# A change to a kernel

A Trainium2 kernel in raw Bass. Each change is traced through the code before it is run; then its result is given, and at the end why.

## The inputs

From the reference program:

~~~python
D_MODEL = 1024
BATCH = 1
SEQ = 256
DEPTH = 1
HEAD_DIM = 64
BRANCH_WIDTH = D_MODEL // 2
N_BRANCHES = 4
N_HEADS = BRANCH_WIDTH // HEAD_DIM
SSM_HEADS = N_HEADS
SSM_GROUPS = 2
SSM_STATE = 128
SSM_CONV = 4
SSM_CHUNK = 256
SSM_BC = SSM_GROUPS * SSM_STATE
SSM_CONV_DIM = BRANCH_WIDTH + 2 * SSM_BC
MOBA_BLOCK = 256
MOBA_TOPK = 3
MOBA_Q_CHUNK = 64
FOX_Q_BLOCK = 128
SWA_WINDOW = 128
SWA_KV_HEADS = 2
REL_BUCKETS = 32
REL_MAX_EXACT = REL_BUCKETS // 2
REL_MAX_DISTANCE = 1024
N_BIAS_HEADS = 2 * N_HEADS
D_FF = 256 * math.ceil(8 * D_MODEL / 3 / 256)
NORM_EPS = 1e-6
SPLIT_SIZES = (
    BRANCH_WIDTH,
    SSM_CONV_DIM,
    SSM_HEADS,
    3 * BRANCH_WIDTH,
    3 * BRANCH_WIDTH,
    N_HEADS,
    BRANCH_WIDTH,
    2 * SWA_KV_HEADS * HEAD_DIM,
    N_BRANCHES * D_MODEL,
)
D_IN_PROJ = sum(SPLIT_SIZES)
SPLIT_POINTS = [int(v) for v in np.cumsum(SPLIT_SIZES)[:-1]]
DEPTH_2 = 2
N_MIXERS = 2
HG_HEADS = 8
HG_DK = D_MODEL // HG_HEADS
HG_CHUNK = 64
def setup_inputs(seed=0):
    out = dict(first_inputs(seed))
    for name, value in second_inputs(seed + 1).items():
        if name != "x":
            out[name + "_2"] = value
    return out
def setup_inputs(seed=0):
    import zlib
    import numpy as np
    out = dict(_drawn_inputs(seed))
    spreads = {}
    factors = {'conv_b': 3.041,
     'sinks': 2.7,
     'norm_mix_2': 2.747,
     'norm_ffn_2': 3.103,
     'norm_final_2': 8.113,
     'hgrn_lb_2': 7.265,
     'hgrn_norm_2': 4.163,
     'lru_conv_b_2': 8.106,
     'lru_ba_2': 64.0,
     'lru_bx_2': 60.647}
    for name, (base, spread) in spreads.items():
        noise = np.random.default_rng([zlib.crc32(name.encode()), seed]).standard_normal(out[name].shape)
        drawn = base * np.exp(spread * noise) if base else spread * noise
        out[name] = jnp.asarray(drawn.astype(out[name].dtype))
    for name, factor in factors.items():
        out[name] = (out[name] * factor).astype(out[name].dtype)
    return out
~~~

## The kernel

This version passes the check below. Parts that the changes do not touch are left out, as marked.

~~~python
import math
from contextlib import ExitStack
import numpy as np
import concourse.bass as bass
from concourse import mybir
f32 = mybir.dt.float32
f32r = mybir.dt.float32r
i32 = mybir.dt.int32
ACT = mybir.ActivationFunctionType
ALU = mybir.AluOpType
D = 1024
FF = 2816
# ... lines 13 to 42 left out
    def wait_ge(self, sem, value):
        if self.passed.get(sem.name, 0) < value:
            self.passed[sem.name] = value
            self.engine.wait_ge(sem, value)
# ... lines 47 to 54 left out
def build(nc, a):
    V, A, G, T, S = nc.vector, nc.scalar, nc.gpsimd, nc.tensor, nc.sync
    vq, aq, gq, tq, sq = Waits(V), Waits(A), Waits(G), Waits(T), Waits(S)
    with ExitStack() as root:
        def sem(name):
            return root.enter_context(nc.semaphore(name))
# ... lines 61 to 72 left out
        vec = sbuf(root, "vec", [128, 128])
# ... lines 74 to 76 left out
        banks = [root.enter_context(nc.psum_tensor(f"bank{i}", [128, 512], f32)) for i in range(8)]
# ... lines 78 to 118 left out
        uc = sbuf(lr, "uc", [128, 8, 256])
        ch = sbuf(lr, "ch", [128, 8, 256], f32r)
        cl = sbuf(lr, "cl", [128, 8, 256], f32r)
        rg = sbuf(lr, "rg", [128, 8, 256])
        ig = sbuf(lr, "ig", [128, 8, 256])
        aT = sbuf(lr, "aT", [128, 8, 256])
        th = sbuf(lr, "th", [128, 8, 256])
# ... lines 126 to 141 left out
        cst = ring[:, 0, 0, 0:40].rearrange("p (i n) -> p i n", n=8)
        l0, l1, lam = vec[:, 104:112], vec[:, 112:120], vec[:, 96:104]
# ... lines 144 to 156 left out
        unit_at = {}
# ... lines 158 to 160 left out
        def cols(key, w, n0, n, kc=8, k0=0):
            unit(key, [(0, n, w[k0 * 128:(k0 + kc) * 128, n0:n0 + n].rearrange("(c p) n -> p c n", p=128))], kc, n)
# ... lines 163 to 196 left out
        for j in range(2):
            cols(("d", j), w_in, 4624 + j * 256, 256)
        unit(("dk",), [(64 * j, 64, w_in[:, 5136 + (j // 2) * 64:5200 + (j // 2) * 64].rearrange("(c p) n -> p c n", p=128))
                       for j in range(4)], 8, 256)
        cols(("dv",), w_in, 5264, 128)
# ... lines 202 to 209 left out
        for j in range(4):
            cols(("hf", j), hw, 1024 + j * 256, 256)
            cols(("hq", j), hw, j * 256, 256)
# ... lines 213 to 217 left out
        ffn_units(1, fi[0], 0, fi[0], FF, fo[0])
        lw = a["lru_w_in_2"][0]
        def lru_gate_unit(h):
            blocks = slice(2 * h, 2 * h + 2)
            unit(("lg", h), [(256 * i, 256, a[name][0, blocks].rearrange("b (c p) n -> p (b c) n", p=128))
                             for i, name in enumerate(("lru_wx_2", "lru_wa_2"))], 4, 512)
        for j in range(4):
            cols(("lu", j), lw, 1024 + 256 * j, 256)
# ... lines 226 to 233 stand in the diff
        NU = len(units)
        raw_value, loads = [], [0] * NS
        for j, (pieces, _, _) in enumerate(units):
            loads[j % NS] += 16 * len(pieces)
            raw_value.append(loads[j % NS])
        starts = [unit_at[k] for k in (("g", 0, 0), ("hf", 0), ("g", 1, 0), ("lu", 0), ("g", 2, 0))] + [NU]
        def on_pool(j, h):
# ... lines 241 to 250 left out
        s_full = [sem(f"bank_full{b}") for b in range(8)]
# ... lines 252 to 259 left out
        s_arg, s_exp, s_vec = sem("exp_argument_set"), sem("exp_set"), sem("vec_done")
# ... lines 261 to 272 left out
        s_pad, s_uch, s_ucl = sem("pad_set"), sem("ch_set"), sem("cl_set")
        s_ax, s_aa, s_ti, s_tr, s_root, s_scan = (sem(n) for n in ("input_gate_set", "decay_set", "gated_input_set", "factor_set", "root_set", "scanned"))
        s_gel, s_gy, s_hs = sem("gelu_set"), sem("gated_set"), sem("lru_out_set")
# ... lines 276 to 278 left out
        def turn(key, b, fills=1):
            fills_of[b] += fills
            turns[key] = (b, evacuations[b], fills_of[b])
            evacuations[b] += 1
            return b
        def free(key):
            b, n, _ = turns[key]
            return s_evac[b], n
        def full(*key):
            b, _, n = turns[key]
            return s_full[b], n
        def evac(*key):
            b, n, _ = turns[key]
            return s_evac[b], n + 1
        def bank_of(*key):
            return banks[turns[key][0]]
        used = {}
# ... lines 296 to 332 left out
        def hi_set(j, h):
            return s_hi[j % NS][h], j // NS + 1
        def lo_set(j, h):
            return s_lo[j % NS][h], j // NS + 1
# ... lines 337 to 358 left out
        def evacuated(*key):
            return s_evac[turns[key][0]]
        def halves_of(by_token):
            return [[(s, i) if by_token else (i, s) for i in range(2)] for s in range(2)]
        def tensor_program():
            rotation, rot_banks, side = [0], [[0, 1, 2]], [0]
            def next_bank():
                rotation[0] += 1
                return rot_banks[0][(rotation[0] - 1) % len(rot_banks[0])]
            def still(out, j, m, xh, xl, ks, hi, lo, i0=0, first=True, last=True):
                wh, wl = whole(whi, j), whole(wlo, j)
# ... lines 370 to 385 left out
            def moving(out, j, t, xh, xl, ks, c0, n, hi, lo, first=True, last=True):
                wh, wl = whole(whi, j), whole(wlo, j)
                r, c = slice(128 * t, 128 * t + 128), slice(c0, c0 + n)
                half_k = units[j][1] // 2
                for i, k in enumerate(ks):
                    tq.wait_ge(*hi_set(j, i // half_k))
                    tq.wait_ge(*hi(k))
                    T.matmul(out, xh[:, k, r], wh[:, i, c], start=first and i == 0, stop=False)
                for i, k in enumerate(ks):
                    tq.wait_ge(*lo_set(j, i // half_k))
                    T.matmul(out, xh[:, k, r], wl[:, i, c], start=False, stop=False)
                for i, k in enumerate(ks):
                    tq.wait_ge(*lo(k))
# ... lines 399 to 402 left out
            def project_columns(key, e, tiles=2):
                j = unit_at[key]
                b = turn(("col", *key), next_bank())
                tq.wait_ge(*free(("col", *key)))
                for m in range(2):
                    t = still(banks[b][:, 256 * m:256 * m + 256], j, m, hh, hl, range(8), *of_norm(e))
                t.then_inc(s_full[b], 1)
                used[j, 0] = used[j, 1] = full("col", *key)
            def project_tokens(key, e, between=None):
                bs = [turn(("tok", *key, 0), next_bank()), turn(("tok", *key, 1), next_bank(), 2)]
                for part in range(2):
                    j = unit_at[(*key, part)]
                    for t in range(2):
                        if part == 0:
                            tq.wait_ge(*free(("tok", *key, t)))
                        tok = moving(banks[bs[t]][:, :], j, t, hh, hl, range(4 * part, 4 * part + 4), 0, 512, *of_norm(e),
                                     first=part == 0, last=part == 1)
                        if t == 1 or part == 1:
                            tok.then_inc(s_full[bs[t]], 1)
                    b, _, n = turns["tok", *key, 1]
                    used[j, 0] = used[j, 1] = (s_full[b], n - 1 + part)
                    if between is not None:
                        between(part)
            def transposes(c, e):
                for n in range(2):
                    b = turn(("tr", e, 2 * c + n), 4 + 2 * n + c)
                    for k in range(2):
                        for t in range(2):
                            col = 512 * c + 256 * n + 128 * k
                            tq.wait_ge(*hn_set(e, 2 * c + t))
                            tq.wait_ge(*free(("tr", e, 2 * c + n)))
                            tok = T.transpose(banks[b][:, 256 * k + 128 * t:256 * k + 128 * t + 128], hn[:, t, col:col + 128], ident[:, :])
                    tok.then_inc(s_full[b], 1)
            def project_pair(keys, e):
                js = [unit_at[key] for key in keys]
                bs = [turn(("col", *key), next_bank(), 2) for key in keys]
                for part in range(2):
                    for i, j in enumerate(js):
                        for m in range(2):
                            if part == 0:
                                tq.wait_ge(*free(("col", *keys[i])))
                            tok = still(banks[bs[i]][:, 256 * m:256 * m + 256], j, m, hh, hl, range(4 * part, 4 * part + 4),
                                        *of_norm(e), i0=4 * part, first=part == m == 0, last=part == m == 1)
                        tok.then_inc(s_full[bs[i]], 1)
                        used[j, part] = (s_full[bs[i]], turns["col", *keys[i]][2] - 1 + part)
                        if part == 1 and i == 0:
                            turn(("fac", e), 4)
                            tq.wait_ge(s_diag, SPREAD[e] + 2)
                            tq.wait_ge(*free(("fac", e)))
                            for t in range(2):
                                tok = T.matmul(banks[4][:, 128 * t:128 * t + 128], diag[:, t, :], ident[:, :], start=True, stop=True)
# ... lines 454 to 460 stand in the diff
                    for t, c in halves[s]:
                        b, name = 4 + 2 * t + c, ("add", e, t, c)
                        if n == 0:
                            turn(name, b, n_units if b == 7 else 1)
                            tq.wait_ge(*free(name))
                        tok = moving(banks[b][:, :], j, t, xh, xl, [2 * n, 2 * n + 1], 512 * c, 512, hi, lo,
                                     first=n == 0, last=n == n_units - 1)
                        if b == 7 or n == n_units - 1:
# ... lines 469 to 484 stand in the diff
                for t, c in halves[1]:
                    turn(("sq", e, t, c), 4 + 2 * t + c, 0)
            for t in range(2):
                for c in range(2):
                    turn(("sq", 0, t, c), 4 + 2 * t + c, 0)
            for t in range(2):
                for c in range(2):
                    b = turn(("tr", 0, 2 * t + c), 4 + 2 * t + c)
                    tq.wait_ge(*hn_set(0, 2 * t + c))
                    tq.wait_ge(s_diag, t + 1)
                    tq.wait_ge(*free(("tr", 0, 2 * t + c)))
# ... lines 496 to 498 left out
                    tok.then_inc(s_full[b], 1)
            project_columns(("xbc", 0), 0)
            turn(("vec",), 6)
            tq.wait_ge(s_small, 256)
            tq.wait_ge(*const("ident"))
            tq.wait_ge(*free(("vec",)))
            T.transpose(banks[6][:, 0:120], vrows, ident[0:120, 0:120]).then_inc(s_full[6], 1)
            turn(("u",), 7)
            tq.wait_ge(*free(("u",)))
            T.matmul(banks[7][0:16, 0:384], rb[:, 0:16], rb[:, 16:400], start=True, stop=True).then_inc(s_full[7], 1)
            for j in range(1, 4):
                project_columns(("xbc", j), 0)
            j = unit_at["dtf",]
            b = turn(("dtf",), next_bank())
            tq.wait_ge(*free(("dtf",)))
            for t in range(2):
                tok = moving(banks[b][:, 16 * t:16 * t + 16], j, t, hh, hl, range(8), 0, 16, *of_norm(0))
            tok.then_inc(s_full[b], 1)
# ... lines 517 to 520 left out
            for tt in range(2):
                b = turn(("xst", tt), 4 + tt)
                tq.wait_ge(*free(("xst", tt)))
# ... lines 524 to 526 left out
                tok.then_inc(s_full[b], 1)
            for g in range(2):
# ... lines 529 to 531 left out
                tq.wait_ge(*free(("cb", g)))
                T.matmul(banks[b][:, 0:256], bt[:, 0:128], ct[:, 0:256], start=True, stop=True)
                T.matmul(banks[b][:, 256:384], bt[:, 128:256], ct[:, 128:256], start=True, stop=True).then_inc(s_full[b], 1)
# ... lines 535 to 537 left out
            tq.wait_ge(*free(("nac",)))
            T.matmul(banks[4][:, 0:8], tri[:, 0, 0:128], aa[:, 0, :], start=True, stop=True)
            T.matmul(banks[4][:, 8:16], tri[:, 0, 128:256], aa[:, 0, :], start=True, stop=False)
            T.matmul(banks[4][:, 8:16], tri[:, 1, 128:256], aa[:, 1, :], start=False, stop=True).then_inc(s_full[4], 1)
            project_tokens(("cv",), 0)
            def mamba_decay(h):
# ... lines 544 to 546 left out
                tq.wait_ge(*free(("dec", h)))
# ... lines 548 to 550 left out
                T.matmul(banks[b][:, 256:384], ident[:, :], negu[:, :], start=False, stop=True).then_inc(s_full[b], 1)
# ... lines 552 to 675 left out
            def level(j, i):
# ... lines 677 to 684 left out
                tq.wait_ge(*free(("lev", j, i)))
# ... lines 686 to 693 left out
                tok.then_inc(s_full[b], 1)
# ... lines 695 to 697 left out
            def outputs(g2):
                for tt in range(2):
# ... lines 700 to 706 left out
                    tq.wait_ge(*free(("oo", g2, tt)))
                    for i in range(4):
                        hd = 4 * g2 + i
                        vs, out = slice(128 * hd, 128 * hd + 128), banks[b][:, 128 * i:128 * i + 128]
# ... lines 711 to 713 left out
                    tok.then_inc(s_full[b], 1)
            def turn_outputs(cs):
                for c in cs:
                    b = turn(("tr", 4, c), c % 2)
                    tq.wait_ge(*free(("tr", 4, c)))
# ... lines 719 to 723 left out
                    tok.then_inc(s_full[b], 1)
# ... lines 725 to 731 left out
                for name in ("hv", "hg"):
                    project_tokens((name, g2), 3, lambda part: levels(name, g2, part))
                if g2 == 0:
                    levels("rest", 0)
                    outputs(0)
            turn_outputs((0, 1))
            levels("rest", 1)
# ... lines 739 to 775 stand in the diff
            def split(j, h):
                if j >= NU or (j, h) in done:
                    return
                done.add((j, h))
                aq.wait_ge(s_raw[j % NS][h], raw_value[j])
                if j >= NS:
                    aq.wait_ge(*used[j - NS, h])
# ... lines 783 to 787 left out
            def use(key, ahead=NS - 1):
                split_to(unit_at[key] + ahead)
            def columns(key, dst, func, scale=1.0):
                use(key)
                b = bank_of("col", *key)
                aq.wait_ge(*full("col", *key))
                A.activation(dst, two(b[:, :]), func, scale=scale).then_inc(evacuated("col", *key), 1)
            def tokens(key, dst, func, scale=(1.0, 1.0)):
                use((*key, 0))
                use((*key, 1))
                for t in range(2):
                    aq.wait_ge(*full("tok", *key, t))
                    A.activation(dst[:, t, :], bank_of("tok", *key, t)[:, :], func, scale=scale[t]).then_inc(evacuated("tok", *key, t), 1)
            def square(e, t, c):
                aq.wait_ge(*free(("sq", e, t, c)))
                A.activation(bank_of("sq", e, t, c)[:, :], x[:, t, 512 * c:512 * c + 512], ACT.Square, scale=1.0 / 32,
                             accum_out=st[:, 2 * t + c:2 * t + c + 1]).then_inc(evacuated("sq", e, t, c), 1)
            def turned(c, e):
                for n in range(2):
                    q = 2 * c + n
                    aq.wait_ge(*full("tr", e, q))
                    A.activation(hh[:, 2 * q:2 * q + 2, :], two(bank_of("tr", e, q)[:, :]), ACT.Copy).then_inc(s_hh, 1)
            def project_pair(keys, e, bc, evacs):
# ... lines 811 to 815 left out
                A.activation(bc[:, :], banks[4][:, 0:256], ACT.Copy).then_inc(evacuated("fac", e), 1)
# ... lines 817 to 820 left out
            def add_product(key, n_units, e, by_token=False, before_last=None, again=None):
                for n in range(n_units):
                    use((*key, n), min(2, n_units - 1 - n))
                if before_last is not None:
                    before_last()
                for s in range(2):
                    if s == 1:
                        j = unit_at[(*key, n_units - 1)]
                        split_to(j + 1)
                        split(j + 2, 0)
                        if e != 8:
                            turned(0, e)
                    for t, c in halves_of(by_token)[s]:
                        square(e, t, c)
                    if again is not None:
                        for t in range(2):
                            y = again[:, t, :]
                            aq.wait_ge(s_y1, 2 * s + t + 1)
                            A.activation(y, y, ACT.Square, scale=1.0 / 32,
                                         accum_out=st[:, 16 + 2 * t + s:17 + 2 * t + s]).then_inc(s_y2, 1)
# ... lines 841 to 851 left out
            def conv_first(dst, src, c, w0, b0, ready, first_set):
                aq.wait_ge(*ready)
                A.activation(dst, src[:, c, 0:256], ACT.Identity, scale=vec[:, w0 + c:w0 + c + 1],
                             bias=vec[:, b0 + c:b0 + c + 1]).then_inc(first_set, 1)
# ... lines 856 to 938 left out
            def attention(n, fills, rest):
                slot = ATT[n][5]
                def exponents(h):
                    s = h % 2
                    lg, pr = ring[:, 0, s, :], ring[:, 1, s, :]
# ... lines 944 to 986 left out
            for c in range(4):
                sl = slice(2 * c, 2 * c + 2)
# ... lines 989 to 1008 left out
            def f_of(j):
                sl = slice(2 * j, 2 * j + 2)
                aq.wait_ge(*evac("col", "hf", j))
                A.activation(kT[:, sl, :], fT[:, sl, :], ACT.Sigmoid, scale=-1.0)
                A.activation(fT[:, sl, :], fT[:, sl, :], ACT.Sigmoid).then_inc(s_fsig, 1)
# ... lines 1014 to 1017 left out
            def levels(*key):
                for j, i in LEVEL.get(key, []):
                    if i == 8:
                        aq.wait_ge(*full("lev", j, 8))
                        A.activation(S01[:, 2 * j:2 * j + 2, :], bank_of("lev", j, 8)[:, 0:256].rearrange("p (h t) -> p h t", h=2),
                                     ACT.Copy).then_inc(evacuated("lev", j, 8), 1)
            def tokens_of(name, g2):
                factors = (factor(3, 0), factor(3, 1))
                sl = slice(512 * g2, 512 * g2 + 512)
# ... lines 1027 to 1029 left out
                for t in range(2):
                    key = ("tok", name, g2, t)
                    aq.wait_ge(*full(*key))
                    if name == "hv":
                        A.activation(vt[:, t, sl], bank_of(*key)[:, :], ACT.Copy, scale=factors[t]).then_inc(evacuated(*key), 1)
                    else:
                        A.activation(sgt[:, t, sl], bank_of(*key)[:, :], ACT.Silu, scale=factors[t]).then_inc(evacuated(*key), 1)
            def outputs(g2):
                for tt in range(2):
                    aq.wait_ge(*full("oo", g2, tt))
                    for i in range(4):
                        t = A.activation(hn[:, tt, 512 * g2 + 128 * i:512 * g2 + 128 * i + 128], bank_of("oo", g2, tt)[:, 128 * i:128 * i + 128],
                                         ACT.Square, accum_out=mstat[:, 8 * tt + 4 * g2 + i:8 * tt + 4 * g2 + i + 1])
                    t.then_inc(s_osq, 1)
            def turn_outputs(cs):
                for c in cs:
                    aq.wait_ge(*full("tr", 4, c))
                    aq.wait_ge(*used[unit_at["hg", 1, 1], 1])
                    A.activation(hh[:, 2 * c:2 * c + 2, :], two(bank_of("tr", 4, c)[:, :]), ACT.Copy).then_inc(s_hh, 1)
# ... lines 1049 to 1063 left out
            levels("rest", 1)
            outputs(1)
            add_product(("ho",), 4, 5, before_last=lambda: turn_outputs((2, 3)))
            feed_forward(1, 5, 6)
            def conv_start(j):
                for c in (2 * j, 2 * j + 1):
                    conv_first(uc[:, c, :], up, c, 40, 72, evac("col", "lu", j), s_conv0)
            def conv_round(j):
# ... lines 1072 to 1125 stand in the diff
            done = set()
            own = own_v
            def split(j, h):
                if j >= NU or (j, h) in done:
                    return
                done.add((j, h))
                if on_pool(j, h):
                    return
                vq.wait_ge(*hi_set(j, h))
# ... lines 1135 to 1139 left out
            def use(key, ahead=NS - 1):
                split_to(unit_at[key] + ahead)
            def by_row(e, t, c, row):
                h = slice(512 * c, 512 * c + 512)
                V.tensor_tensor(hn[:, t, h], x[:, t, h], wrow[:, row % 2, h], ALU.mult).then_inc(s_hn, 1)
            def mean_of(name, e, t, c):
                col = 2 * t
                vq.wait_ge(*evac("sq", e, t, c))
                V.tensor_scalar(name, st[:, col:col + 1], st[:, col + 1:col + 2], EPS, ALU.add, ALU.add).then_inc(s_var, 1)
            def turned(c, e):
                for n in range(2):
                    q = 2 * c + n
                    sl = slice(2 * q, 2 * q + 2)
                    vq.wait_ge(*hh_set(e, 2 * q))
                    V.tensor_tensor(hl[:, sl, :], two(bank_of("tr", e, q)[:, :]), hh[:, sl, :].bitcast(f32),
                                    ALU.subtract).then_inc(evacuated("tr", e, q), 1)
# ... lines 1156 to 1169 left out
            def scaled(dst, key, e, bc):
                vq.wait_ge(*full("col", *key))
                vq.wait_ge(*evac("fac", e))
                V.tensor_tensor(dst, two(bank_of("col", *key)[:, :]), bc[:, :].rearrange("p (o t) -> p o t", o=1).broadcast_to([128, 2, 256]),
                                ALU.mult).then_inc(evacuated("col", *key), 1)
            def add_product(key, n_units, e, ef=None, by_token=False, before_last=None, again=None):
# ... lines 1176 to 1179 left out
                for s in range(2):
# ... lines 1181 to 1187 left out
                    for t, c in halves_of(by_token)[s]:
                        b, xc = bank_of("add", e, t, c), x[:, t, 512 * c:512 * c + 512]
                        vq.wait_ge(*full("add", e, t, c))
                        if ef is None:
                            V.tensor_tensor(xc, xc, b[:, :], ALU.add).then_inc(evacuated("add", e, t, c), 1)
                        else:
                            V.scalar_tensor_tensor(xc, b[:, :], factor(ef, t), xc, ALU.mult, ALU.add).then_inc(evacuated("add", e, t, c), 1)
# ... lines 1195 to 1215 left out
                    elif s == 1:
# ... lines 1217 to 1219 left out
                        for t in range(2):
# ... lines 1221 to 1225 left out
                            V.tensor_scalar(f, f, f1[t], EPS, ALU.mult, ALU.add).then_inc(s_var, 1)
# ... lines 1227 to 1235 left out
            for t in range(2):
                if t == 1:
                    split_to(0)
                for c in range(2):
                    h = (slice(0, 128), slice(4 * c, 4 * c + 4), slice(128 * t, 128 * t + 128))
                    vq.wait_ge(s_hh, 2 * t + c + 1)
                    V.tensor_tensor(hl[h], bank_of("tr", 0, 2 * t + c)[:, :].rearrange("p (k t) -> p k t", k=4), hh[h].bitcast(f32),
                                    ALU.subtract).then_inc(evacuated("tr", 0, 2 * t + c), 1)
            def conv_taps(dst, src, c, w0, n):
# ... lines 1245 to 1248 left out
                V.scalar_tensor_tensor(dst, src[:, c, 3:259], vec[:, w0 + 24 + c:w0 + 25 + c], dst, ALU.mult, ALU.add).then_inc(s_conv, 1)
# ... lines 1250 to 1257 left out
            V.tensor_tensor(y0, bank_of("dtf")[:, 0:32].rearrange("p (t n) -> p t n", n=16), bias16, ALU.add).then_inc(evacuated("dtf"), 1)
# ... lines 1259 to 1262 left out
            def softplus(y, tmp, y_set, n):
# ... lines 1264 to 1267 left out
                vq.wait_ge(*own.mark(V.tensor_scalar(z, e, 2.0, None, ALU.add)))
# ... lines 1269 to 1272 left out
                for k in (15, 13, 11, 9, 7, 5, 3):
                    vq.wait_ge(*own.mark(V.scalar_tensor_tensor(p, p, 1.0 / k, q, ALU.add, ALU.mult)))
                vq.wait_ge(*own.mark(V.scalar_tensor_tensor(p, p, 1.0, z, ALU.add, ALU.mult)))
                vq.wait_ge(*own.mark(V.tensor_scalar(e, y, 0.0, None, ALU.max)))
                return own.mark(V.scalar_tensor_tensor(e, p, 2.0, e, ALU.mult, ALU.add))
            vq.wait_ge(*evac("vec"))
            m = own.mark(V.tensor_tensor(cst[:, 0, :], l0, l1, ALU.max))
            vq.wait_ge(*m)
            V.tensor_tensor(cst[:, 1, :], l0, cst[:, 0, :], ALU.subtract)
            V.tensor_tensor(cst[:, 2, :], l1, cst[:, 0, :], ALU.subtract).then_inc(s_arg, 1)
            vq.wait_ge(s_exp, 1)
            vq.wait_ge(*own.mark(V.tensor_tensor(cst[:, 0, :], cst[:, 1, :], cst[:, 2, :], ALU.add)))
            vq.wait_ge(*own.mark(V.reciprocal(cst[:, 0, :], cst[:, 0, :])))
            V.tensor_tensor(l0, cst[:, 1, :], cst[:, 0, :], ALU.mult)
            vq.wait_ge(*own.mark(V.tensor_tensor(l1, cst[:, 2, :], cst[:, 0, :], ALU.mult)))
# ... lines 1288 to 1295 stand in the diff
            vq.wait_ge(*sp_set)
            V.tensor_tensor(aa, dtf[:, 1, :, 0:8], am[:, 0, 0:1, :].broadcast_to([128, 2, 8]), ALU.mult).then_inc(s_a, 1)
            for j in range(4):
                use(("c", j))
            for tt in range(2):
                vq.wait_ge(*evac("xst", tt))
                V.tensor_tensor(xdt[:, tt, :].rearrange("p (h d) -> p h d", d=64), xst[:, tt, :].rearrange("p (h d) -> p h d", d=64),
                                dtf[:, 1, tt, 0:8].rearrange("p (h o) -> p h o", o=1).broadcast_to([128, 8, 64]), ALU.mult).then_inc(s_xdt, 1)
            vq.wait_ge(*full("nac"))
            V.tensor_scalar(nac, banks[4][:, 0:16].rearrange("p (t n) -> p t n", n=8), -1.0, None, ALU.mult).then_inc(evacuated("nac"), 1)
# ... lines 1306 to 1310 left out
            for h in range(8):
# ... lines 1312 to 1317 left out
                if h >= 2:
                    b, _, last = turns["y", 1]
                    vq.wait_ge(s_full[b], last - 8 + h - 1)
# ... lines 1321 to 1330 left out
            for tt in range(2):
                vq.wait_ge(*own_ym)
                vq.wait_ge(*full("y", 1))
                V.tensor_tensor(ym[:, tt, :], ym[:, tt, :], banks[6 + tt][:, :], ALU.add).then_inc(evacuated("y", tt), 1)
# ... lines 1335 to 1337 left out
            for tt in range(2):
                sc = st[:, 8 + tt:9 + tt]
                vq.wait_ge(s_ysq, tt + 1)
                V.tensor_scalar(sc, sc, 1.0 / 512, EPS, ALU.mult, ALU.add).then_inc(s_var, 1)
# ... lines 1342 to 1345 left out
            def branch(i, j):
                use(("br", i, j))
                for half_ in range(2):
# ... lines 1349 to 1353 left out
                    if i == 0:
                        V.scalar_tensor_tensor(ac, ga, 1.0, bv_, ALU.add, ALU.mult).then_inc(evacuated(*key), 1)
                    else:
                        V.scalar_tensor_tensor(ga, ga, 1.0, bv_, ALU.add, ALU.mult).then_inc(evacuated(*key), 1)
# ... lines 1358 to 1363 left out
            def fill(what):
# ... lines 1365 to 1369 left out
                elif what[0] == "ym":
                    for c in range(2):
                        sl = slice(2 * c, 2 * c + 2)
# ... lines 1373 to 1377 left out
            def attention(n, fills, rest):
                window, slot = ATT[n][4:]
                def logits(h):
                    s, b = h % 2, bank_of("s", n, h)
                    lg, w = ring[:, 0, s, :], window(h)
# ... lines 1383 to 1390 left out
                    for t, (c0, c1, w0) in enumerate(((0, 128, 128), (128, 384, 0))):
                        tok = V.tensor_tensor_reduce(out=lg[:, c0:c1], in0=b[:, c0:c1], in1=w[:, w0:256], op0=ALU.add, op1=ALU.max,
                                                     scale=1.0, scalar=sinks[:, h:h + 1] if n == 3 else -3e38, accum_out=mx[:, t:t + 1])
# ... lines 1394 to 1427 left out
            for c in range(4):
                sl = slice(2 * c, 2 * c + 2)
# ... lines 1430 to 1458 left out
            def f_of(j):
                sl = slice(2 * j, 2 * j + 2)
# ... lines 1461 to 1470 left out
            def level(j, i):
# ... lines 1472 to 1491 left out
                V.copy_predicated(Ss[:, 4 * j:4 * j + 4, :], lev[:, 7 - i:8 - i, :].broadcast_to([128, 4, 128]),
                                  b[:, :].rearrange("p (i t) -> p i t", i=4)).then_inc(evacuated("lev", j, i), 1)
# ... lines 1494 to 1496 left out
            def outputs(g2):
                for tt in range(2):
# ... lines 1499 to 1501 left out
                    V.tensor_scalar(mcol, mcol, 1.0 / 128, EPS, ALU.mult, ALU.add).then_inc(s_var, 1)
# ... lines 1503 to 1507 left out
                    t.then_inc(evacuated("oo", g2, tt), 1)
            def turn_outputs(cs):
                for c in cs:
                    sl = slice(2 * c, 2 * c + 2)
                    vq.wait_ge(*hh_set(4, 2 * c))
                    V.tensor_tensor(hl[:, sl, :], two(bank_of("tr", 4, c)[:, :]), hh[:, sl, :].bitcast(f32),
                                    ALU.subtract).then_inc(evacuated("tr", 4, c), 1)
# ... lines 1515 to 1522 left out
            for t in range(2):
                for h in range(2):
                    cs = slice(512 * h, 512 * h + 512)
# ... lines 1526 to 1537 left out
            add_product(("ho",), 4, 5, before_last=lambda: turn_outputs((2, 3)))
# ... lines 1539 to 1541 left out
                scaled(up[:, 2 * j:2 * j + 2, 3:259], ("lu", j), 6, bc_lr)
            def y_of(j):
                scaled(yg[:, 2 * j:2 * j + 2, :], ("ly", j), 6, bc_lr)
            def conv_unit(j):
                sl = slice(2 * j, 2 * j + 2)
                for c in (2 * j, 2 * j + 1):
                    conv_taps(uc[:, c, :], up, c, 40, 8 + c + 1)
                vq.wait_ge(s_uch, j + 1)
# ... lines 1550 to 1562 stand in the diff
                t.then_inc(s_scan, 1)
            def gated(n):
                sl = slice(2 * n, 2 * n + 2)
                vq.wait_ge(s_gel, n + 1)
                vq.wait_ge(s_scan, n + 1)
                V.tensor_tensor(yg[:, sl, :], yg[:, sl, :], ig[:, sl, :], ALU.mult).then_inc(s_gy, 1)
# ... lines 1569 to 1601 stand in the diff
            add_product(("lo",), 4, 7)
            feed_forward(2, 7, 8)
        def gpsimd_program():
            done = set()
            def split_to(j):
                for i in range(j + 1):
                    split(i)
            def split(j):
                if j >= NU or j in done:
                    return
                done.add(j)
                if on_pool(j, 1):
                    gq.wait_ge(*hi_set(j, 1))
                    G.tensor_tensor(half_of(wlo, j, 1), half_of(raw, j, 1), half_of(whi, j, 1).bitcast(f32), ALU.subtract).then_inc(s_lo[j % NS][1], 1)
            def use(key, ahead=NS - 1):
                split_to(unit_at[key] + ahead)
            def power(col, name, n=1):
                gq.wait_ge(s_var, VAR[name])
                return G.tensor_tensor(col, col, half[:, 0:n], ALU.pow)
            def load_row(i):
                out, src = row_in(i)
                G.dma_start(out, src).then_inc(s_row[i % 2], 16)
            def diagonal(t, base, step):
                gq.wait_ge(*own_p.mark(G.memset(t[:, :], 0.0)))
                return G.affine_select(out=t[:, :], in_=t[:, :], compare_op=ALU.not_equal, fill=1.0, base=base,
                                       pattern=[[step, 128]], channel_multiplier=1)
            def triangle(t, fill, step=1):
                return G.affine_select(out=t, in_=t, compare_op=ALU.is_ge, fill=fill, base=0, pattern=[[step, 128]], channel_multiplier=-step)
            diagonal(ident, 0, -1).then_inc(s_const, 1)
            diagonal(flip, -127, 1).then_inc(s_const, 1)
            G.memset(half[:, :], -0.5).then_inc(s_const, 1)
            G.memset(xbc[:, :, 0:3], 0.0).then_inc(s_const, 1)
            gq.wait_ge(*const("half"))
# ... lines 1635 to 1637 left out
            gq.wait_ge(*hn_set(0, 3))
# ... lines 1639 to 1642 left out
            gq.wait_ge(*m)
# ... lines 1644 to 1646 left out
            gq.wait_ge(*own_p.mark(G.memset(trf[:, :], 1.0)))
            triangle(trf[:, 0:128], 0.0)
            triangle(trf[:, 128:256], 0.0).then_inc(s_const, 1)
            gq.wait_ge(*own_p.mark(G.memset(wfox[:, :], 0.0)))
            triangle(wfox[:, 128:256], NEG, -1).then_inc(s_const, 1)
            gq.wait_ge(*own_p.mark(G.memset(negu[:, :], 0.0)))
            triangle(negu[:, :], NEG).then_inc(s_const, 1)
            use(("xbc", 0))
            gq.wait_ge(*evac("u"))
            G.dma_start(a["u_scratch"], rb[0:16, 16:400]).then_inc(s_u, 16)
# ... lines 1657 to 1659 left out
            gq.wait_ge(s_yn, 2)
            load_row(3)
            def fill(what):
                if what[0] == "bv":
                    use((*what, 1))
                elif what[0] == "ym":
                    gq.wait_ge(s_u, 16)
                    gq.wait_ge(*evac("ym", 0))
# ... lines 1668 to 1678 left out
            def add_product(key, n_units, e, twice=False):
                for n in range(n_units):
                    use((*key, n), min(2, n_units - 1 - n))
                j = unit_at[(*key, n_units - 1)]
                if e == 8:
                    for t in range(2):
                        power(st[:, 10 + t:11 + t], ("n", 8, t)).then_inc(s_pow, 1)
                    return
                split_to(j + 1)
                if not twice:
                    for t in range(2):
                        power(factor(e, t), ("n", e, t)).then_inc(s_pow, 1)
                    if e != 7:
                        gq.wait_ge(*hn_set(e, 3))
                        load_row(ROW[e] + 2)
                else:
                    for t in range(2):
                        power(st[:, 10 + t:11 + t], ("first", t)).then_inc(s_pow, 1)
                    for t in range(2):
                        f = factor(e, t)
                        gq.wait_ge(*own_p.mark(power(f, ("n", e, t))))
                        G.tensor_tensor(f, f, st[:, 10 + t:11 + t], ALU.mult).then_inc(s_pow, 1)
# ... lines 1701 to 1707 left out
            def products(j):
                gq.wait_ge(s_f, j + 1)
                for m in (2, 4, 8, 16, 32, 64):
                    pair = totals(j, m // 2).rearrange("p (n o) -> p n o", o=2)
                    t = G.tensor_tensor(totals(j, m).rearrange("p (n o) -> p n o", o=1), pair[:, :, 0:1], pair[:, :, 1:2], ALU.mult)
                    if m < 64:
                        gq.wait_ge(*own_p.mark(t))
                t.then_inc(s_tot, 1)
            def scaled_gate(g2):
                sl = slice(512 * g2, 512 * g2 + 512)
                for t in range(2):
                    gq.wait_ge(*evac("tok", "hg", g2, t))
                    gq.wait_ge(s_hgw, 32)
                    G.tensor_tensor(sgt[:, t, sl].rearrange("p (h v) -> p h v", v=128), sgt[:, t, sl].rearrange("p (h v) -> p h v", v=128),
                                    nw[:, :].rearrange("p (o v) -> p o v", o=1).broadcast_to([128, 4, 128]), ALU.mult).then_inc(s_g, 1)
            for t in range(2):
                for c in range(2):
                    gq.wait_ge(*full("add", 3, t, c))
            gq.wait_ge(s_y2, 4)
            G.dma_start(lev[:, :, :], a["c_levels"]).then_inc(s_hgw, 16)
            G.dma_start(nw[:, :], a["hgrn_norm_2"].broadcast_to([128, 128])).then_inc(s_hgw, 16)
            G.memset(Ss[:, :, :], 0.0).then_inc(s_z, 1)
            split_to(unit_at["hf", 0] + 3)
# ... lines 1731 to 1735 left out
            gq.wait_ge(s_x1, 4)
# ... lines 1737 to 1739 left out
                use(("hv", g2, 1))
                use(("hg", g2, 1))
                scaled_gate(g2)
                for tt in range(2):
                    power(mstat[:, 8 * tt + 4 * g2:8 * tt + 4 * g2 + 4], ("o", g2, tt), 4).then_inc(s_pow, 1)
            add_product(("ho",), 4, 5)
            feed_forward(1, 6)
            for t in range(2):
# ... lines 1748 to 1764 stand in the diff
        def sync_program():
            S.dma_start(x[:, 0, :], a["x"][0, 0:128, :]).then_inc(s_x[0], 16)
            out, src = row_in(0)
            S.dma_start(out, src).then_inc(s_row[2], 16)
            S.dma_start(x[:, 1, :], a["x"][0, 128:256, :]).then_inc(s_x[1], 16)
            def load(j, h):
                pieces, kc, _ = units[j]
                dst = half_of(raw, j, h)
                if j >= NS:
                    sq.wait_ge(*lo_set(j - NS, h))
                for c0, w, src in pieces:
                    S.dma_start(dst[:, :, c0:c0 + w], src[:, kc // 2 * h:kc // 2 * h + kc // 2, :]).then_inc(s_raw[j % NS][h], 16)
# ... lines 1777 to 1827 left out
~~~

## The check

Each version is built for the chip and then run in the instruction-level simulator with its race detector on. The run must end, and the outputs must be finite and agree with the reference within bounds. A version can fail by a data race, a semaphore race, a deadlock, NaN or inf, wrong values, a read of memory that it has not written, or a refusal by the build. The simulator fills memory that was never written with NaN and refuses most reads of bytes that still belong to an earlier tile.

## Change 1, to the kernel above

~~~diff
--- before.py
+++ after.py
@@ -226,8 +226,8 @@
         cols(("ly", 0), lw, 0, 256)
         lru_gate_unit(0)
         cols(("ly", 1), lw, 256, 256)
+        cols(("ly", 2), lw, 512, 256)
         lru_gate_unit(1)
-        cols(("ly", 2), lw, 512, 256)
         cols(("ly", 3), lw, 768, 256)
         out_units("lo", a["lru_w_out_2"][0])
         ffn_units(2, fi[1], 0, fi[1], FF, fo[1])
@@ -454,7 +454,7 @@
                             tok.then_inc(s_full[4], 1)
                     if part == 0:
                         transposes(1, e)
-            def add_product(key, n_units, xh, xl, hi, lo, e, by_token=False, before_last=None):
+            def add_product(key, n_units, xh, xl, hi, lo, e, by_token=False, before_last=None, tail=3):
                 halves = halves_of(by_token)
                 def part(n, s):
                     j = unit_at[(*key, n)]
@@ -469,16 +469,16 @@
                             tok.then_inc(s_full[b], 1)
                     if s == 1:
                         used[j, 0] = used[j, 1] = (s_full[7], turns["add", e, 1, 1][2] - n_units + n + 1)
-                for n in range(n_units - 3):
+                for n in range(n_units - tail):
                     part(n, 0)
                     part(n, 1)
-                for n in range(n_units - 3, n_units):
+                for n in range(n_units - tail, n_units):
                     if before_last is not None and n == n_units - 2:
                         before_last()
                     part(n, 0)
                 for t, c in halves[0]:
                     turn(("sq", e, t, c), 4 + 2 * t + c, 0)
-                for n in range(n_units - 3, n_units):
+                for n in range(n_units - tail, n_units):
                     if n == n_units - 1 and e != 8:
                         transposes(0, e)
                     part(n, 1)
@@ -739,37 +739,38 @@
             outputs(1)
             add_product(("ho",), 4, hh, hl, *of_norm(4), 5, before_last=lambda: turn_outputs((2, 3)))
             feed_forward(1, 5, 6)
-            def lru_gates(h):
-                u = unit_at["lg", h]
+            def lru_gates(n):
+                u, z = unit_at["lg", n // 2], n % 2
                 wh, wl = whole(whi, u), whole(wlo, u)
                 for i in range(2):
-                    for n in (2 * h, 2 * h + 1):
-                        b = turn(("lg", i, n), next_bank())
-                        for z in range(2):
-                            tq.wait_ge(*hi_set(u, z))
-                            tq.wait_ge(*lo_set(u, z))
-                        tq.wait_ge(s_ucl, n + 1)
-                        tq.wait_ge(*free(("lg", i, n)))
-                        for dd in range(2):
-                            c, out = slice(256 * i + 128 * dd, 256 * i + 128 * dd + 128), banks[b][:, 256 * dd:256 * dd + 256]
-                            for k in (2 * n, 2 * n + 1):
-                                T.matmul(out, wh[:, k - 4 * h, c], ch[:, k, :], start=k == 2 * n, stop=False)
-                                T.matmul(out, wh[:, k - 4 * h, c], cl[:, k, :], start=False, stop=False)
-                                tok = T.matmul(out, wl[:, k - 4 * h, c], ch[:, k, :], start=False, stop=k == 2 * n + 1)
-                        tok.then_inc(s_full[b], 1)
-                used[u, 0] = used[u, 1] = full("lg", 1, 2 * h + 1)
+                    b = turn(("lg", i, n), next_bank())
+                    tq.wait_ge(*hi_set(u, z))
+                    tq.wait_ge(*lo_set(u, z))
+                    tq.wait_ge(s_ucl, n + 1)
+                    tq.wait_ge(*free(("lg", i, n)))
+                    for dd in range(2):
+                        c, out = slice(256 * i + 128 * dd, 256 * i + 128 * dd + 128), banks[b][:, 256 * dd:256 * dd + 256]
+                        for k in (2 * n, 2 * n + 1):
+                            w = 2 * z + k % 2
+                            T.matmul(out, wh[:, w, c], ch[:, k, :], start=k == 2 * n, stop=False)
+                            T.matmul(out, wh[:, w, c], cl[:, k, :], start=False, stop=False)
+                            tok = T.matmul(out, wl[:, w, c], ch[:, k, :], start=False, stop=k == 2 * n + 1)
+                    tok.then_inc(s_full[b], 1)
+                used[u, z] = full("lg", 1, n)
             project_pair([("lu", 0), ("lu", 1)], 6)
             rot_banks[0] = list(range(8))
             project_columns(("lu", 2), 6)
             project_columns(("lu", 3), 6)
             project_columns(("ly", 0), 6)
             lru_gates(0)
+            lru_gates(1)
             project_columns(("ly", 1), 6)
-            lru_gates(1)
             project_columns(("ly", 2), 6)
+            lru_gates(2)
             project_columns(("ly", 3), 6)
+            lru_gates(3)
             rot_banks[0] = [0, 1, 2, 3]
-            add_product(("lo",), 4, ch, cl, lambda k: (s_hs, k // 2 + 1), lambda k: (s_hs, k // 2 + 1), 7)
+            add_product(("lo",), 4, ch, cl, lambda k: (s_hs, k // 2 + 1), lambda k: (s_hs, k // 2 + 1), 7, tail=2)
             feed_forward(2, 7, 8)
         def scalar_program():
             done = set()
@@ -1072,54 +1073,66 @@
                 sl = slice(2 * j, 2 * j + 2)
                 aq.wait_ge(s_conv, 8 + 2 * j + 2)
                 A.activation(ch[:, sl, :], uc[:, sl, :], ACT.Copy).then_inc(s_uch, 1)
-            def conv_unit(j):
-                conv_start(j)
-                conv_round(j)
-            def lru_gates(h):
-                use(("lg", h))
+            def lru_gates(n):
                 for i, (dst, b0) in enumerate(((ig, 88), (rg, 80))):
-                    for n in (2 * h, 2 * h + 1):
-                        aq.wait_ge(*full("lg", i, n))
-                        for dd in range(2):
-                            c = 2 * n + dd
-                            t = A.activation(dst[:, c, :], bank_of("lg", i, n)[:, 256 * dd:256 * dd + 256], ACT.Sigmoid,
-                                             bias=vec[:, b0 + c:b0 + c + 1])
-                        t.then_inc(evacuated("lg", i, n), 1)
-                for c in range(4 * h, 4 * h + 4):
-                    aq.wait_ge(*evac("lg", 1, c // 2))
-                    A.activation(aT[:, c, :], rg[:, c, :], ACT.Exp, scale=vec[:, 96 + c:97 + c])
-                    A.activation(th[:, c, :], rg[:, c, :], ACT.Tanh, scale=vec[:, 120 + c:121 + c]).then_inc(s_aa, 1)
+                    aq.wait_ge(*full("lg", i, n))
+                    aq.wait_ge(s_vec, 1)
+                    for dd in range(2):
+                        c = 2 * n + dd
+                        t = A.activation(dst[:, c, :], bank_of("lg", i, n)[:, 256 * dd:256 * dd + 256], ACT.Tanh, scale=0.5,
+                                         bias=vec[:, b0 + c:b0 + c + 1])
+                    t.then_inc(evacuated("lg", i, n), 1)
+                aq.wait_ge(*evac("lg", 1, n))
+                for c in (2 * n, 2 * n + 1):
+                    A.activation(aT[:, c, :], rg[:, c, :], ACT.Exp, scale=vec[:, 96 + c:97 + c], bias=vec[:, 96 + c:97 + c])
+                    t = A.activation(th[:, c, :], rg[:, c, :], ACT.Tanh, scale=vec[:, 120 + c:121 + c], bias=vec[:, 120 + c:121 + c])
+                t.then_inc(s_aa, 1)
             def root_of(n):
                 sl = slice(2 * n, 2 * n + 2)
                 aq.wait_ge(s_tr, n + 1)
-                A.activation(rg[:, sl, :], rg[:, sl, :], ACT.Sqrt).then_inc(s_root, 1)
+                A.activation(rg[:, sl, :], rg[:, sl, :], ACT.Sqrt, scale=0.25).then_inc(s_root, 1)
             def gelu(n):
                 sl = slice(2 * n, 2 * n + 2)
                 aq.wait_ge(*evac("col", "ly", n))
                 A.activation(yg[:, sl, :], yg[:, sl, :], ACT.Gelu_apprx_tanh).then_inc(s_gel, 1)
             def gated(n):
-                gelu(n)
                 sl = slice(2 * n, 2 * n + 2)
                 aq.wait_ge(s_gy, n + 1)
-                aq.wait_ge(*used[unit_at["lg", 1], 1])
+                aq.wait_ge(*full("lg", 1, n))
                 A.activation(ch[:, sl, :], yg[:, sl, :], ACT.Copy).then_inc(s_uch, 1)
             project_pair([("lu", 0), ("lu", 1)], 6, bc_lr, [lambda: None, lambda: None])
+            conv_start(0)
+            conv_start(1)
             use(("lu", 2))
-            conv_unit(0)
+            conv_start(2)
+            conv_round(0)
             use(("lu", 3))
-            conv_unit(1)
+            conv_start(3)
+            conv_round(1)
             use(("ly", 0))
+            use(("lg", 0))
             lru_gates(0)
-            conv_unit(2)
-            conv_unit(3)
             use(("ly", 1))
+            conv_round(2)
             lru_gates(1)
             use(("ly", 2))
-            for n in range(4):
-                root_of(n)
+            conv_round(3)
+            root_of(0)
+            root_of(1)
+            use(("lg", 1))
             use(("ly", 3))
             for n in range(4):
-                gated(n)
+                gelu(n)
+            gated(0)
+            gated(1)
+            use(("lo", 0))
+            lru_gates(2)
+            lru_gates(3)
+            use(("lo", 1))
+            root_of(2)
+            root_of(3)
+            gated(2)
+            gated(3)
             add_product(("lo",), 4, 7)
             feed_forward(2, 7, 8)
         def vector_program():
@@ -1288,8 +1301,9 @@
             m = own.mark(V.tensor_scalar(cst[:, 4, :], lam, -1.0, None, ALU.mult))
             m = softplus(cst[:, 4, :], [cst[:, i, :] for i in range(4)], m, 2)
             vq.wait_ge(*m)
-            V.tensor_scalar(lam, cst[:, 0, :], -8.0, None, ALU.mult)
-            V.tensor_scalar(vec[:, 120:128], cst[:, 0, :], 8.0, None, ALU.mult).then_inc(s_vec, 1)
+            V.tensor_scalar(lam, cst[:, 0, :], -4.0, None, ALU.mult)
+            V.tensor_scalar(vec[:, 80:96], vec[:, 80:96], 0.5, None, ALU.mult)
+            V.tensor_scalar(vec[:, 120:128], cst[:, 0, :], 4.0, None, ALU.mult).then_inc(s_vec, 1)
             sp_set = softplus(y0, [dtf[:, i, :, :] for i in range(1, 5)], y0_set, 3)
             vq.wait_ge(s_exp, 4)
             vq.wait_ge(*own.mark(V.tensor_scalar(ae, ae, -1.0, None, ALU.mult)))
@@ -1550,13 +1564,13 @@
                 V.tensor_tensor(cl[:, sl, :], uc[:, sl, :], ch[:, sl, :].bitcast(f32), ALU.subtract).then_inc(s_ucl, 1)
             def input_factor(n):
                 sl = slice(2 * n, 2 * n + 2)
-                vq.wait_ge(s_aa, 2 * n + 2)
+                vq.wait_ge(s_aa, n + 1)
+                V.scalar_tensor_tensor(ig[:, sl, :], ig[:, sl, :], 1.0, uc[:, sl, :], ALU.add, ALU.mult)
                 vq.wait_ge(*own.mark(V.tensor_tensor(rg[:, sl, :], aT[:, sl, :], aT[:, sl, :], ALU.mult)))
                 V.scalar_tensor_tensor(rg[:, sl, :], rg[:, sl, :], 1.0, th[:, sl, :], ALU.add, ALU.mult).then_inc(s_tr, 1)
             def scan(n):
                 sl = slice(2 * n, 2 * n + 2)
                 vq.wait_ge(s_root, n + 1)
-                vq.wait_ge(s_ti, n + 1)
                 vq.wait_ge(*own.mark(V.tensor_tensor(rg[:, sl, :], rg[:, sl, :], ig[:, sl, :], ALU.mult)))
                 for c in (2 * n, 2 * n + 1):
                     t = V.tensor_tensor_scan(ig[:, c, :], aT[:, c, :], rg[:, c, :], 0.0, ALU.mult, ALU.add)
@@ -1569,33 +1583,35 @@
                 vq.wait_ge(s_uch, 4 + n + 1)
                 V.tensor_tensor(cl[:, sl, :], yg[:, sl, :], ch[:, sl, :].bitcast(f32), ALU.subtract).then_inc(s_hs, 1)
             project_pair([("lu", 0), ("lu", 1)], 6, [lambda: u_of(0), lambda: u_of(1)])
+            conv_unit(0)
             use(("lu", 2))
             u_of(2)
-            conv_unit(0)
+            conv_unit(1)
             use(("lu", 3))
             u_of(3)
-            conv_unit(1)
             use(("ly", 0))
+            conv_unit(2)
             y_of(0)
             use(("lg", 0))
-            conv_unit(2)
+            use(("ly", 1))
+            y_of(1)
             conv_unit(3)
+            use(("ly", 2))
             input_factor(0)
             input_factor(1)
-            use(("ly", 1))
-            y_of(1)
+            y_of(2)
             use(("lg", 1))
+            scan(0)
+            scan(1)
+            y_of(3)
+            use(("ly", 3))
+            gated(0)
+            gated(1)
+            use(("lo", 0))
             input_factor(2)
             input_factor(3)
-            use(("ly", 2))
-            y_of(2)
-            scan(0)
-            scan(1)
-            use(("ly", 3))
-            y_of(3)
+            use(("lo", 1))
             scan(2)
-            gated(0)
-            gated(1)
             scan(3)
             gated(2)
             gated(3)
@@ -1748,17 +1764,7 @@
                 for c in range(2):
                     gq.wait_ge(*full("add", 6, t, c))
             G.memset(up[:, :, 0:3], 0.0).then_inc(s_pad, 1)
-            def gated_input(h):
-                for n in (2 * h, 2 * h + 1):
-                    sl = slice(2 * n, 2 * n + 2)
-                    gq.wait_ge(*evac("lg", 0, n))
-                    gq.wait_ge(s_ucl, n + 1)
-                    G.tensor_tensor(ig[:, sl, :], ig[:, sl, :], uc[:, sl, :], ALU.mult).then_inc(s_ti, 1)
-            use(("lg", 0))
-            gated_input(0)
-            use(("lg", 1))
-            gated_input(1)
-            use(("ly", 3))
+            use(("lo", 0))
             add_product(("lo",), 4, 7)
             feed_forward(2, 8)
             gq.wait_ge(s_u, 16)
~~~

### Trace

1. Hunks in order.
 - Unit list: ("ly",2) now precedes ("lg",1), which shifts the ring slots of two units.
 - Tensor `add_product`: a new `tail`, default 3; the last call passes 2.
 - Tensor `lru_gates`: one call per n, using half z = n % 2 of unit ("lg", n//2); `used[u, z]` is set per half; calls are interleaved with ly projections.
 - Scalar: `conv_unit` is removed, and `conv_start`, `conv_round`, `lru_gates`, `root_of`, `gelu` and `gated` are reordered; Sigmoid becomes Tanh at scale 0.5; Exp and Tanh gain a bias; `s_aa` counts once per n.
 - Vector constants: `lam` by -4, `vec[:, 80:96]` by 0.5, `vec[:, 120:128]` by 4.
 - Vector `input_factor` takes over the gated input; `scan` drops its `s_ti` wait.
 - Vector order: `conv_unit(0)` precedes `u_of(2)`, and so on.
 - Gpsimd: `gated_input` is removed.

2. Unit order. Counting from lu0 = 0: lu 0..3, ly0 = 4, lg0 = 5, ly1 = 6, ly2 = 7, lg1 = 8, ly3 = 9, lo0 = 10. The tensor order is lu2, lu3, ly0, gates 0 and 1, ly1, ly2, gates 2, ly3, gates 3. Unit 8 is therefore finished (half 1) after unit 9. `split` waits per half on `used[j - NS, h]`, and both halves of lg1 are set, by n = 2 and n = 3. NS is in left-out lines, so slot numbers are not formed.

3. `tail`. With n_units = 4 and tail = 2, the first loop runs n = 0, 1 with both halves, then n = 2, 3 half 0, then n = 2, 3 half 1. `used[j, *]` is set at s == 1 as `turns[...][2] - n_units + n + 1`, which follows the fills of bank 7 in n order: values F-3, F-2, F-1, F. Bank 7 belongs to t = 1, c = 1, in `halves[1]` for either arrangement of `halves_of`. The count holds. Other calls keep tail = 3.

4. Gate weights. For n = 3: u = lg1, z = 1, k = 6, 7, so w = 2 + 0 and 2 + 1. The old index was k - 4h = 2, 3. For n = 1: k = 2, 3, w = 2, 3 against the old 2, 3. The unit has kc = 4, so half 1 is rows 2, 3. The halves waited on are the halves read.

5. Gate arithmetic. sigmoid(z) = 0.5(1 + tanh(z/2)). The bias columns 80:96 are halved to match scale 0.5. The old decay was exp(-8·sp·r); with r = 0.5(1 + t) it is exp(-4·sp·t - 4·sp), which scale and bias columns of 96+c give. The factor tanh(8·sp·r) becomes tanh(4·sp·t + 4·sp), from columns 120+c. The gated input is (1 + t)·uc, twice the wanted value, and `Sqrt` with scale 0.25 halves the root. The values agree.

6. Constants' ordering. Do the scalar reads of 80:96 see the halved values? The scalar `lru_gates` has `aq.wait_ge(s_vec, 1)`, and `s_vec` is incremented by the last of the three vector writes. The vector engine waited on `evac("vec")` before touching these columns, so the halving reads landed data. The three writes touch disjoint columns. This part is ordered.

7. `input_factor`. `vq.wait_ge(s_aa, n + 1)` matches one increment per n. The scalar writes `ig` before `rg`, both before the `s_aa` increment, with `evac("lg",1,n)` waited between. `uc` is the vector engine's own older output, already covered by its `s_uch` wait through the scalar read. The `ig` write in `input_factor` is read in `scan` after `s_root`, which needs `s_tr`, incremented by a later vector instruction. The removed `s_ti` wait has this as its replacement.

8. Scalar and vector order at the convolution. The scalar queue after `project_pair`:
 - `conv_start(0)`, `conv_start(1)`: wait on `evac("col","lu",0)` and `evac("col","lu",1)`, given by `u_of(0)` and `u_of(1)` in the vector `project_pair`.
 - `use(("lu",2))`.
 - `conv_start(2)`: `conv_first(..., evac("col", "lu", j), s_conv0)` does `aq.wait_ge(*ready)` with j = 2.
 - `conv_round(0)`: waits `s_conv` ≥ 10, then `A.activation(ch...)` with `.then_inc(s_uch, 1)`.

 The vector queue after its `project_pair`:
 - `conv_unit(0)`: the taps for c = 0, 1 bring `s_conv` to 10; then `vq.wait_ge(s_uch, j + 1)`, that is `s_uch` ≥ 1; then the `cl` subtraction.
 - `use(("lu",2))`.
 - `u_of(2)`: `scaled(up[:, 4:6, 3:259], ("lu", 2), ...)` with `.then_inc(evacuated("col", "lu", 2), 1)`.

 Does anything else let either side go? The scalar cannot reach `conv_round(0)` before `conv_start(2)` passes, and that needs `u_of(2)`. The vector engine cannot reach `u_of(2)` before `s_uch` ≥ 1, and that needs `conv_round(0)`.

9. Could the wait for `evac("col","lu",2)` be met early or dropped? `evac` returns (s_evac[b], n + 1), with n the evacuations of that bank before this turn. The value n + 1 is reached only by this turn's own evacuation; a later one of the same bank first needs `free` with n + 1. `Waits.wait_ge` drops a wait only if the same queue already waited on that semaphore for at least that value, and no earlier scalar instruction waits for this turn or a later one. The wait stands.

10. Could `s_uch` reach 1 otherwise? The printed increments are in `conv_round` and in the scalar `gated`; both follow `conv_start(2)` on the scalar queue. The `vq.wait_ge(s_uch, ...)` in `conv_unit` is unchanged context. The Trainium skill's page "PSUM — Partial Sum Buffer" states that the ScalarE and VectorE queues are strict FIFO, so neither blocked wait is bypassed. In the old order the vector engine ran `u_of(2)` before `conv_unit(0)`, and the scalar ran `conv_start(0)` and `conv_round(0)` together, so no such cycle existed.

11. The same shape recurs: `conv_start(3)` precedes `conv_round(1)` on the scalar, while `conv_unit(1)` precedes `u_of(3)` on the vector engine. It is a second cycle behind the first. By contrast every start ahead of `conv_round(2)` waits for a `u_of` that precedes `conv_unit(2)` on the vector engine.

12. Later places, briefly. Scalar `gated(n)` overwrites `ch` pair n after `full("lg",1,n)`, and that fill comes after the last matmul reading pair n; matmuls complete in program order. Gpsimd loses only its `ig` work, whose sole waiter was `scan`. None of this is reached.

13. Weighing. The arithmetic, the weight halves and the counts hold. The cycle of steps 8 to 10 does not depend on timing: scalar `conv_start(2)` waits for vector `u_of(2)`, which sits behind the wait on `s_uch` ≥ 1, which sits behind scalar `conv_start(2)`. No earlier race or wrong access shows in the printed lines. The forecast is that the run stops at the start of the LRU convolution, with the scalar and vector engines waiting on each other.

Verdict before the run: it deadlocks (chance of passing: 3 in 100).

### Result

The version deadlocked.

~~~text
DeadlockException: Deadlock detected!
simulate(): machine quiescent with 67 timeline(s) still parked — deadlock:
  core 0 I-10612: parked on SemWait { wait: SyncWait { sync_type: semaphore, id: 131, ant_name: Some("bank_evacuated5"), wait_mode: sem_ge_imm, wait_value: Some(43), wait_reg: None }, receive_overhead_ns: 8 }
  core 0 I-12477: parked on SemWait { wait: SyncWait { sync_type: semaphore, id: 191, ant_name: Some("ch_set"), wait_mode: sem_ge_imm, wait_value: Some(1), wait_reg: None }, receive_overhead_ns: 7 }
[cut]
~~~

## Trying a fix

Steps 8 and 11 found it. `ch_set` ≥ 1 is the vector wait in `conv_unit(0)`; `bank_evacuated5` ≥ 43 is likely `conv_start(2)`; the other waits are cut. Each `conv_round` must precede the later `conv_start` on the scalar queue, in both pairs, which keeps the vector's new order.

~~~diff
--- before.py
+++ after.py
@@ -1105,9 +1105,9 @@
             conv_start(1)
             use(("lu", 2))
+            conv_round(0)
             conv_start(2)
-            conv_round(0)
             use(("lu", 3))
+            conv_round(1)
             conv_start(3)
-            conv_round(1)
             use(("ly", 0))
             use(("lg", 0))
~~~

`conv_round(0)` now needs only the taps of pair 0, so `conv_unit(0)` ends and `u_of(2)` can serve `conv_start(2)`; pair 1 and `u_of(3)` follow likewise. No count changes. The later gates, roots and `use` calls, never yet run, show no further cycle when followed through all queues. The last gate call needs banks evacuated earlier, and `use(("lo", 1))` needs only the first scanned pairs. The left-out splitting and bank numbers remain the risk. Chance of passing: 85 in 100.

The patched version passed the check.

The run confirms that the convolution's waits now clear and that the arithmetic, `tail=2` and later queue orders hold together in the simulator; the patched version was not run on a chip. The patch cures the fault, dropping no wait. It gives up issuing `conv_start(2)` and `conv_start(3)` ahead of the rounds. By the printed lines, putting `u_of(2)` before `conv_unit(0)` and `u_of(3)` before `conv_unit(1)` on the vector queue would also break both cycles; that was not run.

## Why change 1 failed

Two in-order queues stop for good when each holds, behind its own wait, the increment that the other waits for. The code gives the crossed waits, and the Trainium skill's PSUM page gives strict FIFO queues for ScalarE and VectorE; a chip would therefore hang too (not run). Before the change, `u_of(2)` stood ahead of `conv_unit(0)`, and each `conv_start` stood directly before its own `conv_round`.

The trace in hindsight. The forecast was right. Step 8 decided it by writing out both queues, and steps 9 and 10 shut the ways out. Step 9's "no earlier scalar instruction waits for this turn or a later one" and step 10's limit to "the printed increments" rested partly on left-out lines; the parked wait on `ch_set` settles the latter, and the wait on `bank_evacuated5` likely the former. Step 11's second cycle, at `conv_start(3)`, is real in the code but was not reached in the failing run; the patched version does not have it. The arithmetic and ordering closed in steps 3 to 7 and 12 lay past or beside the stop, so the failing run left them open; the patched version keeps those lines and passes.

To carry over. When work on in-order queues that wait for each other is reordered, write their new orders side by side and check that no wait stands ahead of an increment that another queue needs, directly or through further queues, before that same wait can be met.
